# A change to a kernel

A Trainium2 kernel in raw Bass. Each change is traced through the code before it is run; then its result is given, and at the end why.

## The inputs

From the reference program:

~~~python
D_MODEL = 1024
BATCH = 1
SEQ = 1024
DEPTH = 1
CONV_CH = D_MODEL // 2
CONV_WIDTH = 31
N_HEADS = 8
HEAD_DIM = 64
ATTN_WIDTH = N_HEADS * HEAD_DIM
D_FF = ((8 * D_MODEL // 3 + 255) // 256) * 256
Q_BLOCK = 128
EPS = 1e-6
COL_SIZES = (2 * CONV_CH,
             ATTN_WIDTH,
             ATTN_WIDTH,
             ATTN_WIDTH,
             N_HEADS,
             D_MODEL,
             D_MODEL)
IN_COLS = sum(COL_SIZES)
COL_SPLITS = tuple(int(s) for s in np.cumsum(COL_SIZES)[:-1])
CTX_LEN = 256
GRID_W = 64
ATTN_HEADS = 4
ATTN_HEAD_DIM = 64
ATTN_V_DIM = 2 * ATTN_HEAD_DIM
ATTN_QK_W = ATTN_HEADS * 2 * ATTN_HEAD_DIM
ATTN_V_W = ATTN_HEADS * ATTN_V_DIM
CONV_W = 512
CONV_K = 3
MIX_W = ATTN_V_W + CONV_W
PROJ_W = 2 * ATTN_QK_W + ATTN_V_W + 3 * CONV_W
ROPE_BASE = 10000.0
ROT_AXIS = ATTN_HEAD_DIM // 2
N_EXPERTS = 16
CAP_FACTOR = 2
D_EXPERT = 1024
_drawn_inputs = setup_inputs
def setup_inputs(seed=0):
    out = dict(first_inputs(seed))
    for name, value in second_inputs(seed + 1).items():
        if name != "x":
            out[name + "_2"] = value
    return out
def setup_inputs(seed=0):
    import zlib
    import numpy as np
    out = dict(_drawn_inputs(seed))
    spreads = {}
    factors = {'g_conv_ln': 3.253,
     'b_conv_ln': 3.644,
     'g_q': 5.788,
     'g_k': 4.73,
     'norm_post_ffn_2': 4.774,
     'lambda_q1_2': 3.608,
     'lambda_q2_2': 8.0,
     'lambda_k2_2': 8.0,
     'subln_g_2': 5.965}
    for name, (base, spread) in spreads.items():
        noise = np.random.default_rng([zlib.crc32(name.encode()), seed]).standard_normal(out[name].shape)
        drawn = base * np.exp(spread * noise) if base else spread * noise
        out[name] = __import__('jax').numpy.asarray(drawn.astype(out[name].dtype))
    for name, factor in factors.items():
        out[name] = (out[name] * factor).astype(out[name].dtype)
    return out
~~~

## The kernel

This version passes the check below. Parts that the changes do not touch are left out, as marked.

~~~python
from contextlib import ExitStack
import numpy as np
import concourse.bass as bass
from concourse import mybir
ALU = mybir.AluOpType
ACT = mybir.ActivationFunctionType
F32 = mybir.dt.float32
F32R = mybir.dt.float32r
U32 = mybir.dt.uint32
AX = mybir.AxisListType
P = 128
S = 1024
D = 1024
NT = S // P
EPS = 1e-6
NEG = -1e30
KB = 256
CAP = 128
NE = 16
CTX = 256
FF = 2816
NF = FF // P
MISC = 1720
class Queue:
    def __init__(self, engine, sem):
        self.engine, self.sem, self.count, self.seen = engine, sem, 0, {}
    def wait(self, *tickets):
        for t in tickets:
            if t is None:
                continue
            if isinstance(t, list):
                self.wait(*t)
                continue
            sem, value = t
            if self.seen.get(sem.name, 0) < value:
                self.seen[sem.name] = value
                self.engine.wait_ge(sem, value)
    def do(self, fn):
        self.count += 1
        fn(self.engine).then_inc(self.sem, 1)
        return self.sem, self.count
    def run(self, fn):
        fn(self.engine)
class Landing:
    def __init__(self, sem):
        self.sem, self.count = sem, 0
    def dma(self, queue, out, in_):
        self.count += 16
        queue.engine.dma_start(out, in_).then_inc(self.sem, 16)
        return self.sem, self.count
def program(nc, a, out):
    ctx = ExitStack()
    with ctx:
        _program(nc, ctx, a, out)
def _program(nc, ctx, a, out):
    sem = lambda n: ctx.enter_context(nc.semaphore(n))
    pe, dve, act, pool, sp = (
        Queue(e, sem(n)) for e, n in ((nc.tensor, "s_pe"), (nc.vector, "s_dve"), (nc.scalar, "s_act"),
                                      (nc.gpsimd, "s_pool"), (nc.sync, "s_sp")))
    base = (nc.sbuf_base + 31) // 32 * 32
    misc = nc.alloc_sbuf_tensor_at("misc", [P, MISC], F32, offset=base + 201 * 1024)
    cvR = nc.alloc_sbuf_tensor_at("cvr", [P, 32], F32R, offset=base + 201 * 1024 + MISC * 4)
    ps = ctx.enter_context(nc.psum_tensor("ps", [P, 8, 512], F32))
    dram = lambda n, *shape: nc.dram_tensor(n, shape, F32, kind="Internal").ap()
# ... lines 65 to 67 left out
    def land(name):
        if name not in landings:
            landings[name] = Landing(sem("d_" + name))
        return landings[name]
    places = {}
    def view(dtype, kb, shape):
        n = int(np.prod(shape))
        o = int(kb * 1024)
        assert o + 4 * n <= 201 * 1024
        name = f"{'r' if dtype == F32R else 'f'}{o}_{n}"
        if name not in places:
            places[name] = nc.alloc_sbuf_tensor_at(name, [P, n], dtype, offset=base + o)
        v = places[name][:, 0:n]
        if len(shape) == 2:
            v = v.rearrange("p (a b) -> p a b", a=shape[0])
        return v
    reg = lambda kb, *shape: view(F32, kb, shape)
    regR = lambda kb, *shape: view(F32R, kb, shape)
    pair = lambda hi, lo, *shape: (regR(hi, *shape), regR(lo, *shape))
    mpos = [0]
    def m(*shape):
        n = int(np.prod(shape))
        v = misc[:, mpos[0]:mpos[0] + n]
        mpos[0] += n
        assert mpos[0] <= MISC, mpos
        if len(shape) == 2:
            v = v.rearrange("p (a b) -> p a b", a=shape[0])
        return v
    pe_now = lambda: (pe.sem, pe.count)
    everyone = lambda: [(q.sem, q.count) for q in (pe, dve, act, pool) if q.count]
    bfree = [None] * 8
    bnext = [0]
    def bank():
        b = bnext[0] % 8
        bnext[0] += 1
        pe.wait(bfree[b])
        return b
    def mm(o, l, r, start, stop, last):
        fn = lambda e: e.matmul(o, l, r, start=start, stop=stop, skip_group_check=True)
        return pe.do(fn) if last else pe.run(fn)
    def mm3(o, l, r, start, stop, last):
        mm(o, l[0], r[0], start, False, False)
        mm(o, l[0], r[1], False, False, False)
        return mm(o, l[1], r[0], False, stop, last)
    at = lambda p, *idx: (p[0][idx], p[1][idx])
    def tr(o, i, ident_, last):
        fn = lambda e: e.transpose(o, i, ident_)
        return pe.do(fn) if last else pe.run(fn)
    def split(src, dst, waits, free=None):
        hi, lo = dst
        act.wait(*waits)
        act.wait(free)
        t = act.do(lambda e: e.activation(hi, src, ACT.Copy))
        dve.wait(*waits)
        dve.wait(t, free)
        return dve.do(lambda e: e.tensor_tensor(lo, src, hi.bitcast(F32), ALU.subtract))
    def split_psum(src, dst, scale, waits, free=None):
        hi, lo = dst
        act.wait(*waits)
        act.wait(free)
        if scale is None:
            t = act.do(lambda e: e.activation(hi, src, ACT.Copy))
        else:
            t = act.do(lambda e: e.activation(hi, src, ACT.Copy, scale=scale))
        dve.wait(*waits)
        dve.wait(t, free)
        if scale is None:
            return dve.do(lambda e: e.tensor_tensor(lo, src, hi.bitcast(F32), ALU.subtract))
        return dve.do(lambda e: e.scalar_tensor_tensor(out=lo, in0=src, scalar=scale, in1=hi.bitcast(F32),
                                                       op0=ALU.mult, op1=ALU.subtract))
    wparts = regR(169, 3, 2048)
    class Stream:
        def __init__(self, raw, parts, size, name, start=None):
            self.raw, self.parts, self.size, self.name = raw, parts, size, name
            self.specs, self.loaded, self.made, self.used = [], 0, 0, 0
            self.landed, self.ready = {}, {}
            self.raw_free, self.part_free = [start] * len(raw), [start] * len(parts)
            self.free, self.retired, self.where = list(range(len(parts))), [], {}
        def add(self, *specs):
            self.specs += specs
        def load(self):
            while self.loaded < len(self.specs) and self.loaded < self.made + len(self.raw):
                i, r = self.loaded, self.loaded % len(self.raw)
                self.loaded += 1
                sp.wait(self.raw_free[r])
                off = 0
                for c, n, src in self.specs[i]:
                    v = reg(self.raw[r], self.size)[:, off:off + c * n]
                    self.landed[i] = land(f"{self.name}{r}").dma(sp, v.rearrange("p (c n) -> p c n", c=c), src)
                    off += c * n
                assert off <= self.size
        def slot(self, p_):
            if self.parts[p_] in (169, 177, 185) and self.size == 1024 and self.name == "w":
                both = wparts[:, p_, :]
            else:
                both = regR(self.parts[p_], 2 * self.size)
            return both[:, 0:self.size], both[:, self.size:2 * self.size]
        def lend(self, kb, ticket):
            self.parts.append(kb)
            self.part_free.append(ticket)
            self.free.append(len(self.parts) - 1)
        def retire(self, p_):
            self.retired.append(p_)
            self.free = [x for x in self.free if x != p_]
        def make(self, ahead):
            self.load()
            while self.made < len(self.specs) and self.made <= self.used + ahead and self.free:
                i, r, p_ = self.made, self.made % len(self.raw), self.free.pop(0)
                self.where[i] = p_
                n = sum(c * k for c, k, _ in self.specs[i])
                src = reg(self.raw[r], self.size)[:, 0:n]
                dst = tuple(x[:, 0:n] for x in self.slot(p_))
                t = split(src, dst, [self.landed[i]], self.part_free[p_])
                self.ready[i] = t
                self.raw_free[r] = t
                self.made += 1
                self.load()
        def get(self, ahead=3):
            self.make(ahead)
            i = self.used
            self.used += 1
            assert i in self.ready
            pe.wait(self.ready[i])
            out_, off = [], 0
            for c, n, _ in self.specs[i]:
                out_.append(tuple(x[:, off:off + c * n].rearrange("p (c n) -> p c n", c=c)
                                  for x in self.slot(self.where[i])))
                off += c * n
            return self.where[i], out_
        def done(self, slot, ticket):
            self.part_free[slot] = ticket
            if slot not in self.retired:
                self.free.append(slot)
    ident = m(P)
    ones = m(P)
    tri = m(P)
    mask = m(P)
    nhalf = m(64)
    zt = pool.do(lambda e: e.memset(misc[:, 0:MISC], 0.0))
    pool.wait(zt)
    t_ident = pool.do(lambda e: e.affine_select(out=ident, in_=ident, compare_op=ALU.not_equal, fill=1.0, base=0,
                                                pattern=[[-1, P]], channel_multiplier=1))
    t_mask = pool.do(lambda e: e.affine_select(out=mask, in_=mask, compare_op=ALU.is_ge, fill=NEG, base=0,
                                               pattern=[[-1, P]], channel_multiplier=1))
    t_ones = pool.do(lambda e: e.memset(ones, 1.0))
    t_nhalf = pool.do(lambda e: e.memset(nhalf, -0.5))
    pool.wait(t_ones)
    t_tri = pool.do(lambda e: e.affine_select(out=tri, in_=ones, compare_op=ALU.is_ge, fill=0.0, base=0,
                                              pattern=[[1, P]], channel_multiplier=-1))
    consts = [t_ident, t_mask, t_ones, t_nhalf, t_tri]
    x_in = a["x"].rearrange("o s d -> (o s) d")
    xa = lambda i: reg(64 + 4 * i, D)
    xa_t = [land(f"x{i}").dma(sp, xa(i), x_in[i * P:(i + 1) * P, :]) for i in range(8)]
    w_in = a["w_in"][0].rearrange("(c p) n -> p c n", p=P)
    ws = Stream([153, 157, 161], [169, 177, 185], 1024, "w")
    for mt in range(4):
        ws.add([(8, P, w_in[:, :, 512 + mt * P:512 + (mt + 1) * P])], [(8, P, w_in[:, :, mt * P:(mt + 1) * P])])
    ws.add([(8, 8, w_in[:, :, 2560:2568])])
    ws.load()
    rows_a = reg(104, P)
    rows_b = reg(104.5, P)
    crow = reg(105, P)
    colsA = m(56)
    colsB = m(124)
    bfb = m(8)
    gqk = m(2)
    L = land("rows")
    vec = lambda v: v.rearrange("o (c p) -> (o c) p", p=P)
    ra = 0
    where = {}
    for name in ("g_mix", "g_ffn", "norm_pre_mix_2", "norm_pre_ffn_2", "b_dw", "g_conv_ln", "b_conv_ln"):
        v = vec(a[name])
        where[name] = ra
        L.dma(act, rows_a[ra:ra + v.shape[0], :], v)
        ra += v.shape[0]
    where["conv_w"] = ra
    L.dma(act, rows_a[ra:ra + 12, :], a["conv_w_2"].rearrange("o w (c p) -> (o w c) p", p=P))
    ra += 12
    assert ra == 56
    L.dma(act, crow[0:8, :], a["c_2"].rearrange("o (c p) -> (o c) p", p=P))
    L.dma(act, crow[8:16, :], a["c_ctx_2"].rearrange("(c p) -> c p", p=P))
    t_rows = L.dma(act, rows_b[0:124, :], a["w_dw"].rearrange("o w (c p) -> (o w c) p", p=P))
    act.wait(zt)
    L = land("small")
    L.dma(act, bfb, a["b_forget"].to_broadcast([P, 8]))
    L.dma(act, gqk[0:64, 0:1], a["g_q"].rearrange("o d -> d o"))
    t_small = L.dma(act, gqk[0:64, 1:2], a["g_k"].rearrange("o d -> d o"))
    dve.wait(zt)
    t_g1 = dve.do(lambda e: e.memset(gqk[64:66, :], 1.0))
    dve.wait(t_small)
    t_gq = dve.do(lambda e: e.tensor_scalar(gqk[0:64, 0:1], gqk[0:64, 0:1], 0.125, None, ALU.mult))
    ss4 = m(8, 4)
    ss = m(8)
    inv = m(8)
    def rms_inv(n0, n1, size, waits):
        dve.wait(*waits)
        t = dve.do(lambda e: e.tensor_scalar(ss[:, n0:n1], ss[:, n0:n1], 1.0 / size, EPS, ALU.mult, ALU.add))
        pool.wait(t, t_nhalf)
        return pool.do(lambda e: e.tensor_tensor(inv[:, n0:n1], ss[:, n0:n1], nhalf[:, 0:n1 - n0], ALU.pow))
    def xhat(src, scratch, i0, i1, t_inv):
        dve.wait(t_inv)
        for i in range(i0, i1):
            t = dve.do(lambda e: e.tensor_scalar(scratch(i), src(i), inv[:, i:i + 1], None, ALU.mult))
        return t
    t_ss = []
    for i in range(8):
        act.wait(xa_t[i], t_ss[i - 2] if i > 1 else None)
        t_ss.append(act.do(lambda e: e.activation(reg(96 + 4 * (i % 2), D), xa(i), ACT.Square,
                                                  accum_out=ss[:, i:i + 1])))
    x_hat = []
    for i0 in (0, 4):
        t_inv = rms_inv(i0, i0 + 4, 1024.0, t_ss[i0:i0 + 4])
        x_hat.append(xhat(xa, xa, i0, i0 + 4, t_inv))
    pe.wait(t_rows, *consts)
    act.wait(t_rows)
    b = bank()
    tr(ps[:, b, 0:56], rows_a[0:56, :], ident[0:56, 0:56], False)
    tr(ps[:, b, 64:188], rows_b[0:124, :], ident[0:124, 0:124], False)
    t = tr(ps[:, b, 192:208], crow[0:16, :], ident[0:16, 0:16], True)
    dve.wait(t)
    dve.do(lambda e: e.tensor_copy(colsA, ps[:, b, 0:56]))
    t_cols = dve.do(lambda e: e.tensor_copy(colsB, ps[:, b, 64:188]))
    cf = m(8, 2)
    act.wait(t_cols)
    t = act.do(lambda e: e.activation(cf.rearrange("p k r -> p r k"),
                                      ps[:, b, 192:208].rearrange("p (r k) -> p r k", r=2), ACT.Silu))
    bfree[b] = t
    cv = cvR[:, 0:32].rearrange("p (k r) -> p k r", r=4)
    act.wait(t)
    t = act.do(lambda e: e.activation(cv[:, :, 0:2], cf, ACT.Copy))
    dve.wait(t)
    t_cv = dve.do(lambda e: e.tensor_tensor(cv[:, :, 2:4], cf, cv[:, :, 0:2].bitcast(F32), ALU.subtract))
    col = lambda name, i: colsA[:, where[name] + i:where[name] + i + 1]
    act.wait(t_cols, t_gq, t_g1)
    def turned(scratch, dst, i0, i1, gains, biases, temps, t_xh, dst_free, gain_t=None):
        done, late = [], []
        def low():
            k, v, d, t_hi = late.pop()
            dve.wait(t_hi)
            temps[k][1] = dve.do(lambda e: e.tensor_tensor(d[1], v, d[0].bitcast(F32), ALU.subtract))
            done.append(temps[k][1])
        pe.wait(t_xh)
        n = (i1 - i0) * P
        for f in range(8):
            b = bank()
            for i in range(i0, i1):
                t = tr(ps[:, b, (i - i0) * P:(i - i0 + 1) * P], scratch(i)[:, f * P:(f + 1) * P], ident, i == i1 - 1)
            d = at(dst, slice(None), f, slice(i0 * P, i1 * P))
            if biases is None:
                bfree[b] = split_psum(ps[:, b, 0:n], d, gains(f), [t, gain_t], dst_free)
                done.append(bfree[b])
            else:
                k = f % len(temps)
                v = temps[k][0][:, 0:n]
                dve.wait(t, gain_t, temps[k][1])
                t = dve.do(lambda e: e.tensor_scalar(v, ps[:, b, 0:n], gains(f), biases(f), ALU.mult, ALU.add))
                bfree[b] = t
                act.wait(t, dst_free)
                t_hi = act.do(lambda e: e.activation(d[0], v, ACT.Copy))
                if late:
                    low()
                late.append((k, v, d, t_hi))
                dve.wait(dst_free)
        if late:
            low()
        return done
    HT = pair(0, 32, 8, 1024)
    HT_done = []
    for i0 in (0, 4):
        if i0:
            ws.make(2)
        t_xh = x_hat[i0 // 4]
        HT_done.append(turned(xa, HT, i0, i0 + 4, lambda f: col("g_mix", f), None, None, t_xh, None))
    xa_last = pe_now()
    zero = reg(113, D)
    t = pool.do(lambda e: e.memset(zero, 0.0))
    pool.wait(t)
    lz = land("ffz")
    for i in range(NT):
        t_ffz = lz.dma(pool, ff_dram[i * P:(i + 1) * P, :], zero)
    CA = reg(121, 4, 1024)
    CO = reg(137, 4, 1024)
    t_glu = []
    for mt in range(4):
        c = CA[:, mt, :]
        s, (wg,) = ws.get()
        for hf in range(2):
            pe.wait(HT_done[hf])
            h_ = slice(hf * 512, (hf + 1) * 512)
            b = bank()
            for k in range(8):
                t = mm3(ps[:, b, :], at(wg, slice(None), k), at(HT, slice(None), k, h_), k == 0, k == 7, k == 7)
            act.wait(t)
            t1 = act.do(lambda e: e.activation(c[:, h_], ps[:, b, :], ACT.Sigmoid))
            bfree[b] = t1
        ws.done(s, t)
        s, (wa,) = ws.get()
        for hf in range(2):
            h_ = slice(hf * 512, (hf + 1) * 512)
            b = bank()
            for k in range(8):
                t = mm3(ps[:, b, :], at(wa, slice(None), k), at(HT, slice(None), k, h_), k == 0, k == 7, k == 7)
            dve.wait(t1, t)
            t2 = dve.do(lambda e: e.tensor_tensor(c[:, h_], ps[:, b, :], c[:, h_], ALU.mult))
            bfree[b] = t2
            t_glu.append(t2)
        ws.done(s, t)
    conv = {"n": 0, "t": [None] * 4}
    def conv_steps(n):
        for _ in range(n):
            k = conv["n"]
            if k >= 124:
                return
            conv["n"] += 1
            tap, ct = k // 4, k % 4
            w, sh = 30 - tap, tap
            wc = colsB[:, w * 4 + ct:w * 4 + ct + 1]
            if tap == 0:
                dve.wait(*t_glu)
                t = dve.do(lambda e: e.tensor_scalar(CO[:, ct, :], CA[:, ct, :], wc, col("b_dw", ct), ALU.mult,
                                                     ALU.add))
            else:
                dve.wait(conv["t"][ct])
                t = dve.do(lambda e: e.scalar_tensor_tensor(out=CO[:, ct, sh:], in0=CA[:, ct, 0:S - sh], scalar=wc,
                                                            in1=CO[:, ct, sh:], op0=ALU.mult, op1=ALU.add))
            conv["t"][ct] = t
    zf, zb, lf, Lp, cc, ncc = m(64), m(64), m(64), m(8, 8), m(8, 8), m(8, 8)
    s, (wf,) = ws.get()
    pe.wait(*HT_done)
    fgT = reg(105, 1024)
    for hf in range(2):
        b = bank()
        for k in range(8):
            t = mm3(ps[0:8, b, :], at(wf, slice(None), k), at(HT, slice(None), k, slice(hf * 512, hf * 512 + 512)),
                    k == 0, k == 7, k == 7)
        act.wait(t)
        bfree[b] = t_fg = act.do(lambda e: e.copy(fgT[0:8, hf * 512:(hf + 1) * 512], ps[0:8, b, :]))
    ws.done(s, t)
    pe.wait(t_fg)
    b = bank()
    for i in range(NT):
        t = tr(ps[:, b, i * 8:i * 8 + 8], fgT[0:8, i * P:(i + 1) * P], ident[0:8, 0:8], i == 7)
    dve.wait(t, t_small)
    t = dve.do(lambda e: e.tensor_tensor(zf.rearrange("p (a b) -> p a b", a=8),
                                         ps[:, b, 0:64].rearrange("p (a b) -> p a b", a=8),
                                         bfb.rearrange("p (o b) -> p o b", o=1).to_broadcast([P, 8, 8]), ALU.add))
    bfree[b] = t
    dve.wait(t)
    t = dve.do(lambda e: e.tensor_scalar(zb, zf, -1.0, None, ALU.mult))
    dve.wait(t)
    t = dve.do(lambda e: e.tensor_tensor(zb, zb, zf, ALU.max))
    act.wait(t)
    t = act.do(lambda e: e.activation(zb, zb, ACT.Exp, scale=-1.0))
    act.wait(t)
    t = act.do(lambda e: e.activation(zb, zb, ACT.Ln, bias=1.0))
    dve.wait(t)
    t = dve.do(lambda e: e.scalar_tensor_tensor(out=lf, in0=zf, scalar=0.0, in1=zb, op0=ALU.min, op1=ALU.subtract))
    dve.wait(t)
    for i in range(1, 8):
        t = dve.do(lambda e: e.tensor_tensor(Lp[:, i, :], Lp[:, i - 1, :], lf[:, (i - 1) * 8:i * 8], ALU.add))
        dve.wait(t)
    t_lp = t
    QT = reg(64, 2, 1024)
    KT = reg(72, 2, 1024)
    VV = reg(80, 8, P)
    QK = [reg(84 + 1.03125 * j, 4, 66) for j in range(2)]
    SQ = [reg(86.0625 + 1 * j, 256) for j in range(2)]
    OM = [reg(88.0625, P), m(P)]
    PB = [reg(89 + 4 * j, 1024) for j in range(2)]
    PT = [reg(97 + 4 * j, 8, P) for j in range(2)]
    OT = reg(105, 4, 1024)
    st4 = [m(4), m(4)]
    iv4 = [m(4), m(4)]
    nmax = [m(1), m(1)]
    rsum = [m(1), m(1)]
    rinv = [m(1), m(1)]
    pool.wait(xa_last)
    for j in range(2):
        pool.do(lambda e: e.memset(QK[j][:, 0:2, 64:65], 1.0))
        t_aug = pool.do(lambda e: e.memset(QK[j][:, 2:4, 65:66], 1.0))
    qk_free = [None, None]
    sq_rd = [None, None]
    att_done = [xa_last]
    OT_done = []
    pb_free, pt_free, om_free = [None, None], [None, None], [None, None]
    for g in range(4):
        for q in range(3):
            ws.add([(8, P, w_in[:, :, 1024 + q * 512 + g * P:1024 + q * 512 + (g + 1) * P])])
    ws.load()
    def cumulate():
        pe.wait(t_lp)
        b = bank()
        mm(ps[:, b, 0:64], ones, Lp.rearrange("p a b -> p (a b)"), True, False, False)
        t = mm(ps[:, b, 0:64], tri, lf, False, True, True)
        dve.wait(t)
        dve.do(lambda e: e.tensor_copy(cc.rearrange("p a b -> p (a b)"), ps[:, b, 0:64]))
        t_cc = dve.do(lambda e: e.tensor_scalar(ncc.rearrange("p a b -> p (a b)"), ps[:, b, 0:64], -1.0, None,
                                                ALU.mult))
        bfree[b] = t_cc
        pool.wait(t_cc)
    def project(g):
        slots = [ws.get(2 - q)[0] for q in range(3)]
        assert sorted(slots) == [0, 1, 2]
        w = lambda k: (wparts[:, :, k * P:(k + 1) * P], wparts[:, :, 1024 + k * P:1024 + (k + 1) * P])
        seg = dict(enumerate(slots))
        tt = []
        for i in range(NT):
            b = bank()
            for k in range(8):
                t = mm3(ps[:, b, 0:384], at(HT, slice(None), k, slice(i * P, (i + 1) * P)), w(k), k == 0, k == 7,
                        k == 7)
            if i == NT - 1:
                for s_ in range(3):
                    ws.done(s_, t)
            if g == 0 and i == 0:
                cumulate()
            j = i % 2
            if i >= 2:
                turn_qk(*tt[i - 2])
            pq, pk, pv_ = (ps[:, b, seg[q] * P:(seg[q] + 1) * P] for q in range(3))
            act.wait(t, sq_rd[j], xa_last)
            act.do(lambda e: e.activation(SQ[j][:, 0:P], pq, ACT.Square))
            t1 = act.do(lambda e: e.activation(SQ[j][:, P:2 * P], pk, ACT.Square))
            act.wait(*att_done)
            tv = act.do(lambda e: e.copy(VV[:, i, :], pv_))
            dve.wait(t1)
            t2 = dve.do(lambda e: e.tensor_reduce(st4[j], SQ[j].rearrange("p (h d) -> p h d", h=4), AX.X, ALU.add))
            sq_rd[j] = t2
            dve.wait(t2)
            t2 = dve.do(lambda e: e.tensor_scalar(st4[j], st4[j], 1.0 / 64, EPS, ALU.mult, ALU.add))
            pool.wait(t2)
            t3 = pool.do(lambda e: e.tensor_tensor(iv4[j], st4[j], nhalf[:, 0:4], ALU.pow))
            pool.wait(qk_free[j], t_aug)
            hs = lambda x: x[:, i, 2 * g:2 * g + 2].rearrange("p (h o) -> p h o", o=1)
            pool.do(lambda e: e.tensor_copy(QK[j][:, 0:2, 65:66], hs(cc)))
            t4 = pool.do(lambda e: e.tensor_copy(QK[j][:, 2:4, 64:65], hs(ncc)))
            dve.wait(t3, qk_free[j], tv)
            for q, src in ((0, pq), (1, pk)):
                t5 = dve.do(lambda e: e.tensor_tensor(
                    QK[j][:, 2 * q:2 * q + 2, 0:64], src.rearrange("p (h d) -> p h d", h=2),
                    iv4[j][:, 2 * q:2 * q + 2].rearrange("p (h o) -> p h o", o=1).to_broadcast([P, 2, 64]),
                    ALU.mult))
            bfree[b] = [t5, tv]
# ... lines 511 to 514 left out
    def turn_qk(i, j, t4, t5, tv):
# ... lines 516 to 522 left out
        act.wait(t, *att_done)
        act.do(lambda e: e.activation(QT[0:66, :, sl], v[:, 0:2, :], ACT.Copy, scale=gqk[0:66, 0:1]))
        ta = act.do(lambda e: e.activation(KT[0:66, :, sl], v[:, 2:4, :], ACT.Copy, scale=gqk[0:66, 1:2]))
        bfree[b] = ta
        return [ta, tv]
    def attention(g, ready):
# ... lines 529 to 531 left out
        def qk(u):
            i, h = units[u]
            kw = (i + 1) * P
            b0 = 0 if u % 2 == 0 else 2
            pe.wait(bfree[b0], bfree[b0 + 1])
            for c0 in range(0, kw, 512):
# ... lines 538 to 551 left out
        def turn_p(u):
# ... lines 553 to 556 left out
            for c0 in range(0, i + 1, 4):
# ... lines 558 to 560 left out
                for c in range(n):
                    t = tr(ps[:, b, c * P:(c + 1) * P], PB[j][:, (c0 + c) * P:(c0 + c + 1) * P], ident, c == n - 1)
                q = act if c0 == 0 else dve
                q.wait(t, pt_free[j])
                o, i_ = PT[j][:, c0:c0 + n, :].rearrange("p a b -> p (a b)"), ps[:, b, 0:n * P]
                bfree[b] = (act.do(lambda e: e.copy(o, i_)) if c0 == 0 else
                            dve.do(lambda e: e.tensor_copy(o, i_)))
                ts.append(bfree[b])
# ... lines 569 to 586 left out
        def turn_o(i):
            pe.wait(st[("o", i)], bfree[7])
            t = tr(ps[:, 7, 0:P], OM[om[i]], ident, True)
            om_free[om[i]] = t
            act.wait(t, t_ffz)
            bfree[7] = act.do(lambda e: e.copy(OT[:, g, i * P:(i + 1) * P], ps[:, 7, 0:P]))
            OT_done.append(bfree[7])
# ... lines 594 to 613 left out
    GA = reg(64, 8, 1024)
# ... lines 615 to 618 left out
    for mt in range(8):
        cs = slice(mt * P, (mt + 1) * P)
        ws.add([(8, P, w_in[:, :, 3592 + mt * P:3592 + (mt + 1) * P])],
               [(4, P, wco[:, :, cs]), (4, P, wao[:, :, cs])])
    ws.load()
    rs = reg(96, 1024)
    CN = (lambda ct: view(F32R, 100 if ct == 0 else 193 + 4 * (ct - 1) if ct < 3 else 165, [1024]),
# ... lines 626 to 668 left out
    def ln_apply():
        for c in range(4):
            OS_done.append(split(OT[:, c, :], (OTh[:, c, :], OTl[:, c, :]), [*OT_done, ln["last"]]))
        for ct, hf, v, tm in t_cn:
            act.wait(tm)
            t = act.do(lambda e: e.activation(v, v, ACT.Silu, bias=col("b_conv_ln", ct), scale=col("g_conv_ln", ct)))
            h_ = slice(hf * 512, (hf + 1) * 512)
            CN_done.append(split(v, (CN[0](ct)[:, h_], CN[1](ct)[:, h_]), [t, att1_last]))
# ... lines 677 to 736 left out
    X = reg(105, 8, 1024)
    pool.wait(merge_last)
    X_in = [land(f"xr{i}").dma(pool, X[:, i, :], x_in[i * P:(i + 1) * P, :]) for i in range(8)]
    MS = pair(0, 32, 8, 1024)
# ... lines 741 to 747 left out
    def residual(q, i, b, waits, square):
        qs = slice(q * 256, (q + 1) * 256)
        dve.wait(*waits)
        bfree[b] = dve.do(lambda e: e.tensor_tensor(X[:, i, qs], ps[:, b, 0:256], X[:, i, qs], ALU.add))
        if square:
            act.wait(bfree[b], jk_t[i % 2])
            jk_t[i % 2] = act.do(lambda e: e.activation(jk[i % 2], X[:, i, qs], ACT.Square,
                                                        accum_out=ss4[:, i, q:q + 1]))
            return jk_t[i % 2]
    jk, jk_t = [reg(165, 256), reg(166, 256)], [None, None]
    X_t = {}
    for q in range(4):
        s0, (w0,) = ws.get()
        s1, (w1,) = ws.get()
        for i in range(NT):
            b = bank()
            for k in range(8):
                if q == 0 and i == 0:
                    pe.wait(MS_done[k])
                w = at(w0, slice(None), k) if k < 4 else at(w1, slice(None), k - 4)
                t = mm3(ps[:, b, 0:256], at(MS, slice(None), k, slice(i * P, (i + 1) * P)), w, k == 0, k == 7,
                        k == 7)
# ... lines 770 to 775 left out
    def norm_start(scratch, free):
        out_ = []
        for i0 in (0, 4):
            for i in range(i0, i0 + 4):
                dve.wait(X_t[i])
            t = dve.do(lambda e: e.tensor_reduce(ss[:, i0:i0 + 4], ss4[:, i0:i0 + 4, :], AX.X, ALU.add))
            t_inv = rms_inv(i0, i0 + 4, 1024.0, [t])
            dve.wait(free)
            out_.append(xhat(lambda i: X[:, i, :], scratch, i0, i0 + 4, t_inv))
        return out_
# ... lines 786 to 811 left out
    for ct in range(4):
        for o in (2048, 2560, 1536):
            ws.add([(8, P, w2[:, :, o + ct * P:o + (ct + 1) * P])])
    ws.load()
    H2 = pair(0, 32, 8, 1024)
    scr = lambda i: reg(64 + 4 * i, D)
# ... lines 818 to 829 left out
    def ada():
# ... lines 831 to 837 left out
        b = an[1]
        pe.wait(t_cv)
        for k in range(4 * hf_, 4 * hf_ + 4):
            w = at(w0, slice(None), k - 4 * hf_)
            mm(ps[0:4, b, 0:256], cv[:, k, 0:4], w[0], k == 0, False, False)
            t = mm(ps[0:2, b, 0:256], cv[:, k, 0:2], w[1], False, k == 7, k in (3, 7))
        ws.done(s0, t)
        if hf_ == 0:
# ... lines 846 to 848 left out
        bfree[b] = t
# ... lines 850 to 859 left out
    XC = pair(137, 145, 8, CTX)
# ... lines 861 to 885 left out
        bfree[b] = t
        dve.wait(t)
        def gain(dst, name, c0):
            g0 = colsA[:, where[name]:where[name] + 8]
            return dve.do(lambda e: e.scalar_tensor_tensor(out=dst, in0=modT[:, c0:c0 + 8], scalar=1.0, in1=g0,
                                                           op0=ALU.add, op1=ALU.mult))
# ... lines 892 to 906 left out
    def turn_context():
        tmps = [[reg(104, 256), arow_free], [reg(168, 256), None]]
        late_["XC"] = turned(lambda i: xc[i], XC, 0, 2, lambda f: mgc[:, f:f + 1], lambda f: shift(32, f), tmps,
                             late_["s"], late_["s"], late_["mg"])
    for gi, fs in enumerate(groups):
        A = [pair(slots6[j], slots6[j] + 4, 1024) for j in range(len(fs))]
# ... lines 913 to 916 left out
        for fi, f in enumerate(fs):
            s0, (wg,) = ws.get()
            vs = []
            for hf in range(2):
# ... lines 921 to 927 left out
                act.wait(t, v[1])
                t1 = act.do(lambda e: e.activation(v[0], ps[:, b, :], ACT.Silu))
                bfree[b] = t1
                vs.append((v, t1, h_))
# ... lines 932 to 952 left out
        for q in range(4):
# ... lines 954 to 956 left out
            for i in range(NT):
                b = bank()
                for f in range(nf):
                    w = at(w0, slice(None), f) if f < 3 else at(w1, slice(None), f - 3)
                    t = mm3(ps[:, b, 0:256], (A[f][0][:, i * P:(i + 1) * P], A[f][1][:, i * P:(i + 1) * P]), w,
                            f == 0, f == nf - 1, f == nf - 1)
                if i == NT - 1:
                    ws.done(s0, t)
                    ws.done(s1, t)
                X_t[i] = residual(q, i, b, [t, X_t[i] if gi == 0 and q == 0 else None], last)
                if i == NT - 1:
                    ws.make(3)
# ... lines 969 to 987 left out
        bfree[b] = act.do(lambda e: e.copy(K2c[:, mt, :], ps[:, b, 0:CTX]))
        kc_done.append(bfree[b])
    for q in range(2):
        s0, (w0,) = ws.get()
        s1, (w1,) = ws.get()
        for i in range(2):
            b = bank()
            for k in range(8):
                w = at(w0, slice(None), k) if k < 4 else at(w1, slice(None), k - 4)
                t = mm3(ps[:, b, 0:256], at(XC, slice(None), k, slice(i * P, (i + 1) * P)), w, k == 0, k == 7, k == 7)
            act.wait(t)
# ... lines 999 to 1003 left out
    XN = pair(0, 32, 8, 1024)
# ... lines 1005 to 1015 left out
    COS = reg(137, 1024)
    SIN = reg(141, 1024)
    QR = [reg(96 + 2 * j, 512) for j in range(4)]
# ... lines 1019 to 1028 left out
    def rope(j, t1, d, h_):
        pe.wait(t1, t_cs)
        b = bank()
        t = mm(ps[:, b, :], rot, QR[j], True, True, True)
        dve.wait(t, t_cs, t_x3)
        t2 = dve.do(lambda e: e.tensor_tensor(d, ps[:, b, :], SIN[:, h_], ALU.mult))
        bfree[b] = t2
        t3 = dve.do(lambda e: e.tensor_tensor(QR[j], QR[j], COS[:, h_], ALU.mult))
        dve.wait(t2, t3)
        t4 = dve.do(lambda e: e.tensor_tensor(d, d, QR[j], ALU.add))
        qr_free[j] = t4
        QK2_done.append(t4)
    for dst in (Q2, K2):
        for mt in range(4):
            s, (w,) = ws.get()
            for hf in range(2):
# ... lines 1045 to 1051 left out
                act.wait(t, qr_free[j])
                sc_ = 0.125 if dst is Q2 else 1.0
                t1 = act.do(lambda e: e.activation(QR[j], ps[:, b, :], ACT.Copy, scale=sc_))
                bfree[b] = t1
                if pend:
# ... lines 1057 to 1060 left out
    for q in range(2):
        s0, (w0,) = ws.get()
        s1, (w1,) = ws.get()
        for i in range(8):
            b = bank()
            for k in range(8):
                w = at(w0, slice(None), k) if k < 4 else at(w1, slice(None), k - 4)
                t = mm3(ps[:, b, 0:256], at(XN, slice(None), k, slice(i * P, (i + 1) * P)), w, k == 0, k == 7, k == 7)
            if pend:
# ... lines 1070 to 1075 left out
    stacks = [dict(Q=[regR(o, 1024), regR(o + 4, 1024)], K=[regR(o + 8, 1280), regR(o + 13, 1280)],
                   L=regR(o + 18, 1280)) for o in (80, 137)]
    lo_half, hi_half = slice(0, 64), slice(64, 128)
    def build(h, free, maps=(0, 1)):
        sk = stacks[h % 2]
        out_ = []
        for mp in maps:
            own, other = ((lo_half, hi_half), (hi_half, lo_half))[mp]
            q_, qs, ks, kl = Q2[own, h, :], sk["Q"][mp], sk["K"][mp], sk["L"]
            act.wait(free, QK2_done, kc_done)
            t1 = act.do(lambda e: e.activation(qs[own, :], q_, ACT.Copy))
            dve.wait(t1)
            out_.append(dve.do(lambda e: e.tensor_tensor(qs[other, :], q_, qs[own, :].bitcast(F32), ALU.subtract)))
            for k_, c in ((K2[own, h, :], slice(0, 1024)), (K2c[own, h, :], slice(1024, 1280))):
                t1 = act.do(lambda e: e.activation(ks[own, c], k_, ACT.Copy))
                dve.wait(t1)
                out_.append(dve.do(lambda e: e.tensor_tensor(kl[own, c], k_, ks[own, c].bitcast(F32),
                                                             ALU.subtract)))
                out_.append(act.do(lambda e: e.activation(ks[other, c], k_, ACT.Copy)))
        return out_
    SK_done = {0: build(0, None)}
    CV = lambda ct: reg(137 + 4 * ct, 1024)
# ... lines 1098 to 1100 left out
    for ct in range(4):
# ... lines 1102 to 1104 left out
        for n_ in range(3):
            s, (w,) = ws.get()
            for hf in range(2):
# ... lines 1108 to 1116 left out
                elif n_ == 1:
                    dve.wait(t, t4s[hf])
                    bfree[b] = dve.do(lambda e: e.tensor_tensor(u[:, h_], ps[:, b, :], u[:, h_], ALU.mult))
                    t5s.append(bfree[b])
                else:
                    ps_.append((b, t, h_))
            ws.done(s, t)
# ... lines 1124 to 1141 left out
    MX = pair(0, 32, 8, 1024)
    PA = [[reg(160 + 10 * j, 1280), reg(165 + 10 * j, 1280)] for j in range(3)]
# ... lines 1144 to 1157 left out
    for i, nm in enumerate(("lambda_q1_2", "lambda_k1_2", "lambda_q2_2", "lambda_k2_2")):
        t_sg = gsl.dma(pool, lams[:, i * 64:(i + 1) * 64], a[nm].to_broadcast([P, 64]))
    dve.wait(t_sg)
    t_sg = dve.do(lambda e: e.tensor_scalar(subg[:, 1:2], subg[:, 0:1], 0.8, None, ALU.mult))
# ... lines 1162 to 1167 left out
    dve.wait(t1)
    t1 = dve.do(lambda e: e.tensor_tensor(lamc[:, 4:5], lamc[:, 3:4], lamc[:, 2:3], ALU.subtract))
    dve.wait(t1)
    t_lam = dve.do(lambda e: e.tensor_scalar(lamc[:, 5:6], lamc[:, 4:5], -0.2, None, ALU.add))
    nlam = lamc[:, 5:6]
    MXc_done = []
    Xt = lambda i: reg(80 + 4 * i, D) if i < 4 else reg(137 + 4 * (i - 4), D)
    G1, G2 = reg(96, D), reg(125, D)
    X3_in = []
    def x3_back(i0, i1, free):
        pool.wait(free)
        for i in range(i0, i1):
            X3_in.append(land(f"xr{i}").dma(pool, Xt(i), x3_dram[i * P:(i + 1) * P, :]))
    def mod_row(dst, chunk, norm, tmp, free, name):
        pool.wait(*free)
        lg = land(name)
        cs = slice(chunk * D, (chunk + 1) * D)
        lg.dma(pool, dst, mod_dram[0:1, cs].to_broadcast([P, D]))
        lg.dma(pool, tmp[0], mod_dram[2:3, cs].to_broadcast([P, D]))
        lg.dma(pool, tmp[1], a["b_ada_2"][:, cs].to_broadcast([P, D]))
        t = lg.dma(pool, tmp[2], a[norm].to_broadcast([P, D]))
        def combined():
            dve.wait(t)
            t1 = dve.do(lambda e: e.tensor_tensor(dst, dst, tmp[0], ALU.add))
            dve.wait(t1)
            t1 = dve.do(lambda e: e.tensor_tensor(dst, dst, tmp[1], ALU.add))
            dve.wait(t1)
            return dve.do(lambda e: e.tensor_tensor(dst, dst, tmp[2], ALU.mult))
# ... lines 1196 to 1216 left out
    def expo(u, mp):
        j, b0 = u % 3, 3 * mp
        sv, t1 = st[("x", u, mp)]
        act.wait(t1, p_free[j], w_idle)
        t2 = act.do(lambda e: e.activation(PA[j][mp], sv, ACT.Exp, bias=m8[j][mp], accum_out=s8[j][mp]))
        bfree[b0] = bfree[b0 + 1] = bfree[b0 + 2] = t2
        st[("e", u, mp)] = t2
    def combine(u):
        j = u % 3
        r_, s_ = r8[j], s8[j]
        dve.wait(st[("e", u, 0)], st[("e", u, 1)], t_lam)
        t1 = dve.do(lambda e: e.reciprocal(r_[1], s_[1]))
        st[("r", u)] = dve.do(lambda e: e.reciprocal(r_[0], s_[0]))
        dve.wait(t1)
        t1 = dve.do(lambda e: e.tensor_scalar(r_[1], r_[1], s_[0], nlam, ALU.mult, ALU.mult))
        dve.wait(t1)
        st[u] = dve.do(lambda e: e.scalar_tensor_tensor(out=PA[j][0], in0=PA[j][1], scalar=r_[1],
                                                        in1=PA[j][0], op0=ALU.mult, op1=ALU.add))
    tb67 = [0]
    def bank67():
        b = 6 + tb67[0] % 2
        tb67[0] += 1
        pe.wait(bfree[b])
        return b
    def turn_p2(u, groups_):
        j = u % 2
        pe.wait(st[u])
        for c0 in groups_:
            n = min(4, 10 - c0)
            b = bank67()
            for c in range(n):
                t = tr(ps[:, b, c * P:(c + 1) * P], PA[u % 3][0][:, (c0 + c) * P:(c0 + c + 1) * P], ident, c == n - 1)
            o = PTa[j][:, c0:c0 + n, :] if c0 < 8 else PTb[j]
            o, i_ = o.rearrange("p a b -> p (a b)"), ps[:, b, 0:n * P]
            act.wait(t, pt2_free[j], SK_done[0])
# ... lines 1252 to 1254 left out
    def pv2(u):
# ... lines 1256 to 1258 left out
        for c in range(10):
            pe.wait(st[("t", u, c // 4 * 4)])
            v_ = V2[:, c, h * P:(h + 1) * P] if c < 8 else V2c[:, c - 8, h * P:(h + 1) * P]
            w_ = PTa[j][:, c, :] if c < 8 else PTb[j][:, c - 8, :]
            t = mm(ps[:, b, 0:P], w_, v_, c == 0, c == 9, c == 9)
        pt2_free[j] = t
        act.wait(t, st[("r", u)], om2_free[j])
        bfree[b] = act.do(lambda e: e.activation(OM2[j], ps[:, b, 0:P], ACT.Copy, scale=r8[u % 3][0]))
        act.wait(bfree[b], sq_free[0])
        t1 = act.do(lambda e: e.activation(SQ2, OM2[j], ACT.Square, accum_out=sub_ss[j]))
# ... lines 1269 to 1276 left out
    def fin2(u):
        h, i = units[u]
        j = u % 2
        b = bank67()
        pe.wait(st[("m", u)])
        t = tr(ps[:, b, 0:P], OM2[j], ident, True)
        om2_free[j] = t
        bfree[b] = split_psum(ps[:, b, 0:P], at(MX, slice(None), h, slice(i * P, (i + 1) * P)), subg[:, 1:2],
                              [t, t_sg])
        MXa_done.append(bfree[b])
# ... lines 1287 to 1292 left out
    for u in range(nu + 3):
# ... lines 1294 to 1320 left out
        if u == 3 * NT + 5:
            t_G1 = g1_rest()
            wo.raw_free = [t_G1] * 5
            wo.load()
    att2_last = pe_now()
    x3_back(4, 8, att2_last)
# ... lines 1327 to 1343 left out
    def x4_norm(i):
        t_inv = rms_inv(i, i + 1, 1024.0, [X4_t[i]])
        dve.wait(t_inv, wo_ready, wo2_last if i > 4 else None)
        t = dve.do(lambda e: e.tensor_scalar(scr4(i), Xt(i), inv[:, i:i + 1], None, ALU.mult))
        pool.wait(t)
        X4h_t.append(t)
        lst.dma(pool, xh_dram[i * P:(i + 1) * P, :], scr4(i))
    wo2_last = None
    for i in range(NT):
# ... lines 1353 to 1360 left out
        v = ps[:, b0:b0 + 2, :].rearrange("p a b -> p (a b)")
        act.wait(t, att2_last, X4_t[i - 2] if i > 1 else None)
        t1 = act.do(lambda e: e.activation(junk[j], v, ACT.Square, accum_out=mst[j][:, 0:1]))
        dve.wait(t1)
# ... lines 1365 to 1370 left out
        bfree[b0] = bfree[b0 + 1] = t2
# ... lines 1372 to 1376 left out
        if i == NT - 1:
            wo2_last = pe_now()
        for k in (i - 2,) if i < NT - 1 else range(i - 2, NT):
            if k >= 0:
                x4_norm(k)
    XM = reg(0, 8, 1024)
    XM_done = []
    t_xhd = (lst.sem, lst.count)
    for i0 in (0, 4):
        pe.wait(X4h_t[i0:i0 + 4])
        for f in range(8):
# ... lines 1388 to 1391 left out
            if f % 2:
                act.wait(t, wo2_last)
                bfree[b] = act.do(lambda e: e.activation(d, ps[:, b, :], ACT.Identity, bias=shift(16, f),
                                                         scale=mg2[:, f:f + 1]))
            else:
                dve.wait(t, wo2_last)
                bfree[b] = dve.do(lambda e: e.tensor_scalar(d, ps[:, b, :], mg2[:, f:f + 1], shift(16, f), ALU.mult,
# ... lines 1399 to 1403 left out
    for e_ in range(NE):
        for nm in ("w_gate_2", "w_up_2", "w_down_2"):
            w = a[nm][0, e_].rearrange("(c p) n -> p c n", p=P)
            for q in range(2):
                for k in (0, 4):
                    es.add([(4, 512, w[:, k:k + 4, q * 512:(q + 1) * 512])])
    es.load()
    lgT = reg(64, 1024)
    affT, w1_ = reg(105, 512), reg(107, 512)
# ... lines 1413 to 1417 left out
    AB = reg(76.5, 64)
# ... lines 1419 to 1429 left out
        bfree[b] = act.do(lambda e: e.copy(lgT[0:NE, hf * 512:(hf + 1) * 512], ps[0:NE, b, :]))
# ... lines 1431 to 1437 left out
    lg8 = lg.rearrange("p a (h e) -> p (a h) e", h=2)
    bc = lambda x: x.rearrange("p (a o) -> p a o", o=1).to_broadcast([P, 8, NE])
    dve.wait(t, scr4_last, t_xhd)
    t = dve.do(lambda e: e.tensor_reduce(mx8, v, AX.X, ALU.max))
    dve.wait(t)
    t = dve.do(lambda e: e.tensor_tensor(lg8, v, bc(mx8), ALU.subtract))
    bfree[b_l] = t
    act.wait(t)
# ... lines 1446 to 1458 left out
    bfree[b] = t
# ... lines 1460 to 1476 left out
    bfree[b] = t
# ... lines 1478 to 1484 left out
    t_gT = dve.do(lambda e: e.tensor_tensor(gT, A_, B_, ALU.max))
    t1 = dve.do(lambda e: e.tensor_tensor(dif, Ai, Bi, ALU.subtract))
    dve.wait(t1)
    t1 = dve.do(lambda e: e.tensor_scalar(dif, dif, -512.0, None, ALU.add))
# ... lines 1489 to 1492 left out
    bfree[b] = t
# ... lines 1494 to 1497 left out
    XS = [reg(96 + 4 * j, D) for j in range(2)]
    XST = [pair(48 + 8 * j, 52 + 8 * j, 8, P) for j in range(2)]
    HIT = [pair(64 + 8 * j, 68 + 8 * j, 8, P) for j in range(2)]
    HID = [reg(105 + 4 * j, D) for j in range(2)]
    YS = [reg(113 + 4 * j, D) for j in range(3)]
# ... lines 1503 to 1507 left out
    def gather(e_):
        j = e_ % 2
        pool.wait(t_iT, t_xhd, xs_free[j], wo2_last)
        lg_ = land(f"xs{j}")
        lg_.count += 16
        pool.engine.indirect_dma_start(
            XS[j], None, xh_dram, bass.IndirectOffsetOnAxis(ap=iT[:, e_:e_ + 1], axis=0),
            bounds_check=S - 1).then_inc(lg_.sem, 16)
        xs_t[e_] = (lg_.sem, lg_.count)
# ... lines 1517 to 1544 left out
    for e_ in range(NE):
# ... lines 1546 to 1548 left out
        for n_ in range(4):
# ... lines 1550 to 1557 left out
            if n_ < 2:
                h_ = HID[j][:, n_ * 512:(n_ + 1) * 512]
                act.wait(t, route_last)
                t1 = act.do(lambda e: e.activation(h_, ps[:, b, :], ACT.Silu))
                bfree[b] = t1
                bs[n_] = t1
            else:
                h_ = HID[j][:, (n_ - 2) * 512:(n_ - 1) * 512]
                dve.wait(bs[n_ - 2], t)
# ... lines 1567 to 1586 left out
        for q in range(2):
# ... lines 1588 to 1596 left out
            act.wait(t, ys_t[jy], t_gT, route_last)
            bfree[b] = act.do(lambda e: e.activation(o, ps[:, b, :], ACT.Copy, scale=gT[:, e_:e_ + 1]))
            ty.append(bfree[b])
        down_t[e_] = t
# ... lines 1601 to 1609 left out
    for i in range(NT):
        f_ = reg(4 * i, D)
        sp.wait(sc_last[0], pe_last)
        tf = land(f"f{i}").dma(sp, f_, ff_dram[i * P:(i + 1) * P, :])
        act.wait(tf, pe_last, jk_t[i % 2])
        jk2 = reg(32 + 4 * (i % 2), D)
# ... lines 1616 to 1623 left out
        t_out = lo.dma(act, out2[i * P:(i + 1) * P, :], f_)
    sp.wait(t_out)
_INS = ["x", "g_mix", "w_in", "b_forget", "w_dw", "b_dw", "g_conv_ln", "b_conv_ln", "w_conv_out", "g_q", "g_k",
        "w_attn_out", "w_out", "g_ffn", "w_ffn_in", "w_ffn_out", "c_2", "ctx_2", "c_ctx_2", "w_ada_2", "b_ada_2",
        "norm_pre_mix_2", "norm_post_mix_2", "norm_pre_ffn_2", "norm_post_ffn_2", "w_in_2", "conv_w_2",
        "lambda_q1_2", "lambda_k1_2", "lambda_q2_2", "lambda_k2_2", "subln_g_2", "w_out_2", "w_router_2",
        "w_gate_2", "w_up_2", "w_down_2"]
def _tables():
    f = np.float32
    row = np.repeat(np.arange(16, dtype=f), 64)
    colv = np.tile(np.arange(64, dtype=f), 16)
# ... lines 1635 to 1645 left out
def kernel(**inputs):
# ... lines 1647 to 1652 left out
    for name, v in every.items():
        v = np.ascontiguousarray(v)
        arrays[f"in_{name}_dram"] = v
        args[name] = nc.dram_tensor(f"in_{name}_dram", v.shape, mybir.dt.from_np(v.dtype), kind="ExternalInput").ap()
    o = nc.dram_tensor("out_0_dram", (1, S, D), F32, kind="ExternalOutput").ap()
# ... lines 1658 to 1661 left out
~~~

## The check

Each version is built for the chip and then run in the instruction-level simulator with its race detector on. The run must end, and the outputs must be finite and agree with the reference within bounds. A version can fail by a data race, a semaphore race, a deadlock, NaN or inf, wrong values, a read of memory that it has not written, or a refusal by the build. The simulator fills memory that was never written with NaN and refuses most reads of bytes that still belong to an earlier tile. The race detector takes semaphore waits and drains, with what follows from them, as order. Queue order serves between TensorE's matmuls and transposes, except in the row-tile case below; on another engine it does not order a compute instruction's write after an earlier compute instruction's read, whatever the distance. It also counts as data races, when nothing orders them, two engines on one PSUM bank and 32-partition quadrant, reads included; two matmuls from different row tiles of one tiling mode into one bank and quadrant; and two Pool instructions in which different Q7 cores both read or both write the same 16 partitions, the cores being counted from each operand's start partition. A wait on an engine's compute instruction covers its earlier compute instructions. Most reads of SBUF or PSUM bytes last written under another tensor's name are refused, padding included.

## Change 1, to the kernel above

~~~diff
--- before.py
+++ after.py
@@ -223,7 +223,6 @@
     for mt in range(4):
         ws.add([(8, P, w_in[:, :, 512 + mt * P:512 + (mt + 1) * P])], [(8, P, w_in[:, :, mt * P:(mt + 1) * P])])
     ws.add([(8, 8, w_in[:, :, 2560:2568])])
-    ws.load()
     rows_a = reg(104, P)
     rows_b = reg(104.5, P)
     crow = reg(105, P)
@@ -238,20 +237,21 @@
     for name in ("g_mix", "g_ffn", "norm_pre_mix_2", "norm_pre_ffn_2", "b_dw", "g_conv_ln", "b_conv_ln"):
         v = vec(a[name])
         where[name] = ra
-        L.dma(act, rows_a[ra:ra + v.shape[0], :], v)
+        L.dma(sp, rows_a[ra:ra + v.shape[0], :], v)
         ra += v.shape[0]
     where["conv_w"] = ra
-    L.dma(act, rows_a[ra:ra + 12, :], a["conv_w_2"].rearrange("o w (c p) -> (o w c) p", p=P))
+    L.dma(sp, rows_a[ra:ra + 12, :], a["conv_w_2"].rearrange("o w (c p) -> (o w c) p", p=P))
     ra += 12
     assert ra == 56
-    L.dma(act, crow[0:8, :], a["c_2"].rearrange("o (c p) -> (o c) p", p=P))
-    L.dma(act, crow[8:16, :], a["c_ctx_2"].rearrange("(c p) -> c p", p=P))
-    t_rows = L.dma(act, rows_b[0:124, :], a["w_dw"].rearrange("o w (c p) -> (o w c) p", p=P))
-    act.wait(zt)
+    L.dma(sp, crow[0:8, :], a["c_2"].rearrange("o (c p) -> (o c) p", p=P))
+    L.dma(sp, crow[8:16, :], a["c_ctx_2"].rearrange("(c p) -> c p", p=P))
+    t_rows = L.dma(sp, rows_b[0:124, :], a["w_dw"].rearrange("o w (c p) -> (o w c) p", p=P))
+    ws.load()
+    sp.wait(zt)
     L = land("small")
-    L.dma(act, bfb, a["b_forget"].to_broadcast([P, 8]))
-    L.dma(act, gqk[0:64, 0:1], a["g_q"].rearrange("o d -> d o"))
-    t_small = L.dma(act, gqk[0:64, 1:2], a["g_k"].rearrange("o d -> d o"))
+    L.dma(sp, bfb, a["b_forget"].to_broadcast([P, 8]))
+    L.dma(sp, gqk[0:64, 0:1], a["g_q"].rearrange("o d -> d o"))
+    t_small = L.dma(sp, gqk[0:64, 1:2], a["g_k"].rearrange("o d -> d o"))
     dve.wait(zt)
     t_g1 = dve.do(lambda e: e.memset(gqk[64:66, :], 1.0))
     dve.wait(t_small)
@@ -288,15 +288,8 @@
     dve.do(lambda e: e.tensor_copy(colsA, ps[:, b, 0:56]))
     t_cols = dve.do(lambda e: e.tensor_copy(colsB, ps[:, b, 64:188]))
     cf = m(8, 2)
-    act.wait(t_cols)
-    t = act.do(lambda e: e.activation(cf.rearrange("p k r -> p r k"),
-                                      ps[:, b, 192:208].rearrange("p (r k) -> p r k", r=2), ACT.Silu))
-    bfree[b] = t
-    cv = cvR[:, 0:32].rearrange("p (k r) -> p k r", r=4)
-    act.wait(t)
-    t = act.do(lambda e: e.activation(cv[:, :, 0:2], cf, ACT.Copy))
-    dve.wait(t)
-    t_cv = dve.do(lambda e: e.tensor_tensor(cv[:, :, 2:4], cf, cv[:, :, 0:2].bitcast(F32), ALU.subtract))
+    bfree[b] = t_cf = dve.do(lambda e: e.tensor_copy(cf.rearrange("p k r -> p r k"),
+                                                     ps[:, b, 192:208].rearrange("p (r k) -> p r k", r=2)))
     col = lambda name, i: colsA[:, where[name] + i:where[name] + i + 1]
     act.wait(t_cols, t_gq, t_g1)
     def turned(scratch, dst, i0, i1, gains, biases, temps, t_xh, dst_free, gain_t=None):
@@ -391,6 +384,13 @@
                 t = dve.do(lambda e: e.scalar_tensor_tensor(out=CO[:, ct, sh:], in0=CA[:, ct, 0:S - sh], scalar=wc,
                                                             in1=CO[:, ct, sh:], op0=ALU.mult, op1=ALU.add))
             conv["t"][ct] = t
+    act.wait(t_cf)
+    t = act.do(lambda e: e.activation(cf, cf, ACT.Silu))
+    cv = cvR[:, 0:32].rearrange("p (k r) -> p k r", r=4)
+    act.wait(t)
+    t = act.do(lambda e: e.activation(cv[:, :, 0:2], cf, ACT.Copy))
+    dve.wait(t)
+    t_cv = dve.do(lambda e: e.tensor_tensor(cv[:, :, 2:4], cf, cv[:, :, 0:2].bitcast(F32), ALU.subtract))
     zf, zb, lf, Lp, cc, ncc = m(64), m(64), m(64), m(8, 8), m(8, 8), m(8, 8)
     s, (wf,) = ws.get()
     pe.wait(*HT_done)
~~~

### Trace

1. The hunks in order.
 - Hunk 1 removes `ws.load()` after the weight specs. It touches the raw slots at 153, 157 and 161 KiB and semaphores `d_w0` to `d_w2`.
 - Hunk 2, first part: eleven row DMAs into `rows_a`, `crow` and `rows_b` move from `act` to `sp`, on semaphore `d_rows`.
 - Hunk 2, second part: `ws.load()` is reinserted after them. `act.wait(zt)` becomes `sp.wait(zt)`, and the three DMAs into `bfb` and `gqk` move to `sp`, on `d_small`.
 - Hunk 3: the Silu that read PSUM and wrote `cf`, and the two halves of `cv`, leave the setup. One `dve` `tensor_copy` from `ps[:, b, 192:208]` to `cf` takes their place and gives `t_cf` and `bfree[b]`.
 - Hunk 4: after `conv_steps`, `act` runs Silu in place on `cf`, then the `cv` high copy, and `dve` makes the low half and `t_cv`.

2. Moved `ws.load()`. The loop runs while `self.loaded < self.made + len(self.raw)`, so with `made` = 0 it issues specs 0, 1 and 2 and stops. `raw_free` is `[None]*3`, so no wait is emitted. The destinations are 153–157, 157–161 and 161–165 KiB. The rows lie at 104–105.5 KiB and `xa` at 64–96 KiB, so nothing overlaps. All three loads are issued before `sp.wait(zt)`. `self.landed[i]` is first consumed by `ws.make(2)` or `ws.get()`, both later in the text. Closed.

3. Row counts. There are seven vectors, one `conv_w_2`, two for `crow` and one `w_dw`, which is 11 DMAs and a final value of 176. `t_rows` is `(d_rows, 176)`. Both `pe.wait(t_rows, *consts)` and `act.wait(t_rows)` ask for the whole total, so no partial count is used as evidence. The Trainium skill's page on DMA says that only the full increment shows that the data landed, and that holds here. For `d_small` there are three DMAs and `t_small` = 48, also the total. Closed as to semaphores.

4. Can `sp.wait(zt)` block? `zt` is `(s_pool, 1)`, from `pool.do(lambda e: e.memset(misc[:, 0:MISC], 0.0))`, the first Pool instruction, with no wait before it. `sp` therefore passes. The `bfb` and `gqk` destinations are in `misc` and are written after the memset. `dve` keeps its own `dve.wait(zt)` before `memset(gqk[64:66, :], 1.0)`. Rows 64 and 65 are disjoint from the DMA rows 0–63. Closed.

5. What else did the removed `act.wait(zt)` cover? It stood on the `act` queue ahead of every compute instruction of that engine, so those that write `misc` must be listed. The first is in the loop over `t_ss`:
 `act.wait(xa_t[i], t_ss[i - 2] if i > 1 else None)`
 `act.do(... activation(reg(96 + 4 * (i % 2), D), xa(i), ACT.Square, accum_out=ss[:, i:i + 1]))`.
 `ss = m(8)` is a slice of `misc`, and the assertion in `m` keeps it within `MISC` = 1720. Each `accum_out` therefore writes 4 bytes per partition inside the range that the Pool memset writes.

6. Is another order present between that memset and the first Square? Trip i = 0: `act` waits only for `xa_t[0]` = `(d_x0, 16)`. That DMA was issued by `sp` near the head of its queue, before the new `sp.wait(zt)`, and `sp` had waited for nothing from Pool. So `d_x0` reaching 16 carries no knowledge of `s_pool`.
 Trip i = 1: the wait is `(d_x1, 16)`, with the same origin.
 Trip i = 4: the waits are `(d_x4, 16)` and `t_ss[2]`, an `s_act` value.
 Trip i = 7: `(d_x7, 16)` and `t_ss[5]`. None includes `s_pool`.

7. Could an earlier `act` instruction have gained the order? Before the change `act` carried the row DMAs, the wait and the small DMAs, and then the Squares. After it, the printed `act` queue between the start and the Squares is empty, because all fourteen DMAs now sit on `sp`. Lines 65 to 67 are left out, but they precede the creation of `zt`, so they cannot wait for it. The helpers `split` and `split_psum` are not called before the loop. `pool.wait(zt)`, `sp.wait(zt)` and `dve.wait(zt)` order only their own queues. `act.wait(t_rows)` and `act.wait(t_cols, t_gq, t_g1)` come after all eight Squares. The write of `ss[:, 0:1]` by ScalarE and the write of the same bytes by GpSimd therefore have no path between them.

8. Does timing hide it? The memset covers 1720 elements per partition, while the x load is 512 KiB and the skill's DMA page gives about 2 µs of fixed cost plus transfer time. The memset may well finish first, so values would probably be right. Between compute instructions on two engines the detector takes only semaphore waits and drains, with what follows from them, as order, and the skill's overview page describes the engines as independent, synchronised only through semaphores. Likely timing is not an order, so the pair is a data race.

9. The new `dve` copy. It follows `dve.wait(t)` with `t` the last of the three transposes, and shares the bank only with the two `dve` copies before it. One PSUM input and an SBUF fp32 output are legal for VectorE. The shapes are `[P, 2, 8]` on both sides. `cf` was zeroed by the memset, and `dve` had waited for `zt`. `bfree[b]` = `t_cf` is the last reader of the bank. Closed.

10. The late Silu. `act.wait(t_cf)` precedes the in-place Silu, `act.wait(t)` precedes the high copy, and `dve.wait(t)` precedes the subtraction. `cv` is the `cvr` tensor, outside `misc`, and its first printed reader on TensorE is inside `ada`, after `pe.wait(t_cv)`. Parts of `ada` are left out, but the matmul that reads `cv` is printed behind that wait. `cf = m(8, 2)` keeps its position, so the offsets of later `m` calls are unchanged. Closed.

11. Reuse of the row area. `fgT = reg(105, 1024)` overlaps `crow`, whose reader is the third transpose. Before writing `fgT`, `act` waits for a later `pe` ticket, which covers that transpose. Closed.

12. Weighing. The fault of steps 5 to 7 is present on every schedule, because no wait links the Pool memset of `misc` with ScalarE's `accum_out=ss[:, i:i + 1]`. It is met at the first ScalarE instruction. No hang, unwritten read or illegal operand was found. The forecast is a data race in SBUF between the memset and the first Square.

Verdict before the run: it fails with a data race (chance of passing: 4 in 100).

### Result

The version failed with a data race.

~~~text
RaceCondition: Single-core race (core 0)
WRITE(misc_49) without proper synchronization with prior op WRITE(misc_49) which is Pool instruction #5, but this WRITE is only synchronized with Pool instructions through #4.
Prior Instruction I-52 :  PL Memset out=[dt.float32@misc_49_set:[[1720, 128], [1, 1720]]] mode=Const constant=0  update:S[s_pool]++1
Current Instruction I-110 : ACT Activation wait:S[d_x0]>=16 out=[dt.float32@f98304_1024_109_set:[[1024, 128], [1, 1024]], dt.float32@misc_49_set+798:[[1720, 128], [1, 1]]] in=[dt.float32@f65536_1024_64_set:[[1024, 128], [1, 1024]], 0, 1, 0] func=ActivationFunctionType.Square  update:S[s_act]++1
~~~

## Trying a fix

Steps 5 to 7 found it. I-52 is the `misc` memset, Pool #5, which gives `zt`; I-110 is the first Square, waiting only for `d_x0`, whose `accum_out` writes at +798, `ss[:, 0:1]`. ScalarE needs `zt` before that; the loop's own wait serves all eight Squares.

~~~diff
--- before.py
+++ after.py
@@ -272,5 +272,5 @@
     t_ss = []
     for i in range(8):
-        act.wait(xa_t[i], t_ss[i - 2] if i > 1 else None)
+        act.wait(zt, xa_t[i], t_ss[i - 2] if i > 1 else None)
         t_ss.append(act.do(lambda e: e.activation(reg(96 + 4 * (i % 2), D), xa(i), ACT.Square,
                                                   accum_out=ss[:, i:i + 1])))
~~~

The first trip now waits for `(s_pool, 1)`, and `seen` drops the repeats, so every later ScalarE write into `misc` comes after the memset, as before the change. Pool reaches `zt` without waiting, so no cycle can form. The fourteen DMAs stay on `sp` and Silu stays late. What remains is a second fault hidden by the first, in the moved Silu or in left-out lines; the printed waits on `t_cf` and `t_cv` look sufficient. Chance of passing: 93 in 100.

The patched version passed the check.

The pass confirms that the missing `zt` order was the only fault the check meets here; the patched version was not run on a chip. The patch cures the fault: `wait_ge` is emitted once, at i = 0, and orders the memset before all eight Squares. It gives up only a start of the Squares ahead of the memset, which the kernel before the change did not allow either. One `act.wait(zt)` before the loop would serve equally.

## Why change 1 failed

The deciding rule, that only semaphore waits and drains and what follows from them give order here, is the check's. The Trainium skill's overview agrees for the chip: unsynchronised access to the same memory is a real hazard. Before the change, `act.wait(zt)`, written for the small DMAs, protected the Squares as well. A late memset would zero a sum of squares. The load's latency makes that unlikely (not run).

The trace in hindsight. The forecast was right; steps 5 to 7 decided it. Step 8 rightly refused to count likely timing as order. Step 4 calls the memset the first Pool instruction, while the message numbers it Pool #5: it is the first only among those that `pool.do` counts on `s_pool`, and the step's conclusion that `sp` passes stands. Step 7 touched left-out lines but argued soundly that they precede `zt`; step 10 rested on the printed part of `ada`. The patched version keeps the moved DMAs, the `t_cf` copy and the late Silu, so the pass bears out, for the simulator, what steps 2, 3, 4, 9, 10 and 11 closed.

To carry over. When DMAs move to another queue and their wait moves with them, list every later instruction on the old queue that the wait also ordered, side outputs such as `accum_out` into a memset region included.
